# A change to a kernel

A Trainium2 kernel in raw Bass. Each change is traced through the code before it is run; then its result is given, and at the end why.

## The inputs

From the reference program:

~~~python
D_MODEL = 1024
BATCH = 1
SEQ = 512
DEPTH = 1
HEAD_DIM = 64
HEADS_PER_GROUP = 4
DILATION_GROUPS = ((128, 1), (512, 4), (2048, 16))
N_GROUPS = len(DILATION_GROUPS)
N_ATTN_HEADS = N_GROUPS * HEADS_PER_GROUP
ATTN_WIDTH = N_ATTN_HEADS * HEAD_DIM
ATTN_OUT_WIDTH = HEADS_PER_GROUP * HEAD_DIM
QUERY_BLOCK = 128
CONV_WIDTH = D_MODEL // 2
CONV_KERNEL = 31
N_BRANCHES = 2
SPLIT_POINTS = (ATTN_WIDTH, 2 * ATTN_WIDTH, 3 * ATTN_WIDTH, 3 * ATTN_WIDTH + 2 * CONV_WIDTH)
IN_COLS = 3 * ATTN_WIDTH + 2 * CONV_WIDTH + N_BRANCHES * D_MODEL
N_BUCKETS = 32
MAX_DISTANCE = 2048
N_EXPERTS = 16
N_EXPERT_GROUPS = 4
EXPERTS_PER_GROUP = N_EXPERTS // N_EXPERT_GROUPS
TOP_K = 2
D_FF_EXPERT = D_MODEL
MOE_BLOCK = 128
ALPHA = (2 * DEPTH) ** 0.25
BETA = (8 * DEPTH) ** -0.25
LN_EPS = 1e-5
kernel_name = "hybrid_dilated_attn_conformer_grouped_moe_deepnorm"
_drawn_inputs = setup_inputs
def setup_inputs(seed: int = 0) -> dict:
    key = jax.random.key(seed)
    ks = jax.random.split(key, 18)
    f32 = jnp.float32
    def nrm(k, shape, fan_in, scale=1.0):
        return jax.random.normal(k, shape, f32) * (scale * fan_in ** -0.5)
    def gain(k, shape):
        return 1.0 + 0.02 * jax.random.normal(k, shape, f32)
    def small(k, shape):
        return 0.02 * jax.random.normal(k, shape, f32)
    x = jax.random.normal(ks[0], (BATCH, SEQ, D_MODEL), f32)
    w_in = nrm(ks[1], (DEPTH, D_MODEL, IN_COLS), D_MODEL)
    w_in = w_in.at[..., 2 * ATTN_WIDTH:3 * ATTN_WIDTH].multiply(BETA)
    return {
        "x": x,
        "w_in": w_in,
        "w_attn_out": nrm(ks[2], (DEPTH, ATTN_OUT_WIDTH, D_MODEL), ATTN_OUT_WIDTH),
        "w_conv_out": nrm(ks[3], (DEPTH, CONV_WIDTH, D_MODEL), CONV_WIDTH),
        "w_o": nrm(ks[4], (DEPTH, D_MODEL, D_MODEL), D_MODEL, BETA),
        "conv_w": nrm(ks[5], (DEPTH, CONV_KERNEL, CONV_WIDTH), CONV_KERNEL),
        "conv_b": small(ks[6], (DEPTH, CONV_WIDTH)),
        "conv_ln_g": gain(ks[7], (DEPTH, CONV_WIDTH)),
        "conv_ln_b": small(ks[8], (DEPTH, CONV_WIDTH)),
        "ln_mix_g": gain(ks[9], (DEPTH, D_MODEL)),
        "ln_mix_b": small(ks[10], (DEPTH, D_MODEL)),
        "expert_w_gate_up": nrm(ks[11], (DEPTH, N_EXPERTS, D_MODEL, 2 * D_FF_EXPERT), D_MODEL, BETA),
        "expert_w_down": nrm(ks[12], (DEPTH, N_EXPERTS, D_FF_EXPERT, D_MODEL), D_FF_EXPERT, BETA),
        "ln_ffn_g": gain(ks[13], (DEPTH, D_MODEL)),
        "ln_ffn_b": small(ks[14], (DEPTH, D_MODEL)),
        "router_w": nrm(ks[15], (D_MODEL, N_EXPERTS), D_MODEL),
        "rel_bias": 0.5 * jax.random.normal(ks[16], (N_BUCKETS, N_ATTN_HEADS), f32),
    }
def setup_inputs(seed=0):
    import zlib
    import numpy as np
    out = dict(_drawn_inputs(seed))
    spreads = {}
    factors = {'conv_b': 6.404,
     'conv_ln_g': 25.363,
     'conv_ln_b': 64.631,
     'ln_ffn_g': 20.876,
     'ln_ffn_b': 21.752,
     'rel_bias': 20.761,
     'ln_mix_b': 2.702,
     'w_attn_out': 3.86}
    for name, (base, spread) in spreads.items():
        noise = np.random.default_rng([zlib.crc32(name.encode()), seed]).standard_normal(out[name].shape)
        drawn = base * np.exp(spread * noise) if base else spread * noise
        out[name] = __import__('jax').numpy.asarray(drawn.astype(out[name].dtype))
    for name, factor in factors.items():
        out[name] = (out[name] * factor).astype(out[name].dtype)
    return out
~~~

## The kernel

This version passes the check below. Parts that the changes do not touch are left out, as marked.

~~~python
from contextlib import ExitStack
import math
import numpy as np
import concourse.bass as bass
from concourse import mybir
F32 = mybir.dt.float32
F32R = mybir.dt.float32r
I32 = mybir.dt.int32
ALU = mybir.AluOpType
ACT = mybir.ActivationFunctionType
AX = mybir.AxisListType
P = 128
D = 1024
S = 512
NT = S // P
KT = D // P
HD = 64
NG = 3
DIL = (1, 4, 16)
HPG = 4
GW = HPG * HD
AW = NG * GW
CW = D // 2
CT = CW // P
TAPS = 31
NBUCKET = 32
MAXDIST = 2048
NE = 16
EG = 4
FF = D
ALPHA = 2.0 ** 0.25
EPS = 1e-5
NEG = -1.0e30
GTW = 384
CH = 2048
# ... lines 36 to 42 stand in the diff
HALF = P // 2
STRIP = 32
STACK = 32 + HPG
FRONT = KT // 2
SHARE = (2, 3, 1, 1, 1, 4, 2, 6, 1, 3, 3, 3, 3, 3, 2, 2)
WIDE = 7
BY_PLACE = (0, 1, WIDE, 5, 9, 10, 11, 12, 13, 6, 14, 15, 2, 3, 4, 8)
FIXED = NE - 1
SECOND = TAB - 1
SKIP = 8 * S
STEPS = [(i, half) for i in range(FIXED) for half in ((None,) if SHARE[i] <= 3 else (0, 1))]
EXTRA = len(STEPS) - FIXED
def strips_of(i):
    return SHARE[i] if isinstance(i, int) else SHARE[FIXED]
# ... lines 57 to 65 stand in the diff
    i, half = STEPS[j]
    return SHARE[i] if half is None else SHARE[i] // 2
def gate_bank(j):
    return 0 if isinstance(j, int) and j == 0 else 3
def gates(half):
    return GU if half is None else GU // 2
def downs(half):
    return DN if half is None else DN // 2
def chunk_places():
    gate, down, at = [], [], 0
    for j, (i, half) in enumerate(STEPS):
        gate.append(at)
        at += gates(half)
        if j > 0:
            down.append(at)
            at += downs(STEPS[j - 1][1])
    return gate, down, at
GATE_AT, DOWN_AT, STATIC = chunk_places()
SPLIT = {GATE_AT[j] + c for j, (_, half) in enumerate(STEPS) if half is not None for c in range(gates(half))}
LATE = STATIC - 12 * FIXED
def mixer_chunks():
    q0, k0, v0, u0, g0 = 0, AW, 2 * AW, 3 * AW, 3 * AW + 2 * CW
    out = []
    for half in range(2):
        out += [("in", u0 + half * CC), ("in", u0 + CW + half * CC)]
    out += [("in", q0), ("in", k0), ("in", v0)]
    out += [("in", q0 + GW), ("in", k0 + GW), ("vpair", 0), ("vpair", 1)]
    out += [("in", q0 + 2 * GW), ("in", k0 + 2 * GW)]
    out += [("in", g0 + D + c * CC) for c in range(4)]
# ... lines 95 to 125 left out
    plan, at = {}, 0
# ... lines 127 to 138 left out
def build(nc, x, w_in, w_attn_out, w_conv_out, w_o, conv_w, conv_b, conv_ln_g, conv_ln_b,
# ... lines 140 to 142 left out
    with ctx:
        base = (nc.sbuf_base + 63) // 64 * 64
        KB = 1024
        def at(name, shape, dt, kb):
            return nc.alloc_sbuf_tensor_at(name, shape, dt, offset=base + int(kb * KB)).ap()
        def sem(name):
            return ctx.enter_context(nc.semaphore(name))
        xh = at("xh", [P, KT, S], F32R, 0)
        xl = at("xl", [P, KT, S], F32R, 16)
        raw_m = [at(f"raw_m{s}", [P, CH], F32, 32 + 8 * s) for s in range(RM)]
        hi_m = [at(f"hi_m{s}", [P, CH], F32R, 56 + 8 * s) for s in range(HM)]
        lo_m = [at(f"lo_m{s}", [P, CH], F32R, 72 + 8 * s) for s in range(HM)]
        qk = at("qk", [P, 2, 2, 2, S], F32, 88)
        sg0 = at("sg0", [P, KT, S], F32, 88)
        x1 = at("x1", [P, NT, D], F32, 88)
        vv = [at(f"vv{g}", [P, NT, GW], F32, (104, 108, 156)[g]) for g in range(NG)]
        bm = at("bm", [P, 2, 2, 2 * P], F32, 112)
        bm12 = at("bm12", [P, 2, 2, 2, P], F32, 116)
        sc = at("sc", [P, 2, 2, 2, 2 * P], F32, 120)
        glu = at("glu", [P, 2, S], F32, 120)
        aTh = at("aTh", [P, 2, S], F32R, 120)
        aTl = at("aTl", [P, 2, S], F32R, 124)
        pT = at("pT", [P, 2 * S], F32, 128)
        oT = at("oT", [P, NG, 2, S], F32, 132)
        sg1 = at("sg1", [P, KT, S], F32, 144)
        xt = at("xt", [P, NT, D], F32, 144)
        hg = at("hg", [P, CT, S + TAPS - 1], F32, 160)
        ctm = at("ctm", [P, NT, CW], F32, 160)
        cacc = at("cacc", [P, CT, S], F32, 168.5)
        ch = at("ch", [P, CT, S], F32R, 168.5)
        cl = at("cl", [P, CT, S], F32R, 176.5)
        cwt_rows = at("cwt_rows", [TAPS + 3, CW], F32, 132)
        btab = at("btab", [NBUCKET + 1, NG, GTW], F32, 176.5)
# ... lines 176 to 185 stand in the diff
        ye = [at(f"ye{s}", [P, D], F32, (116, 120)[s]) for s in range(2)]
        pick = at("pick", [P, 512], F32, 192.5)
        zeros = at("zeros", [P, 512], F32, 192.5)
        last_pick = at("last_pick", [P, NT, P], F32, 192.5)
        ye_last = at("ye_last", [P, 512], F32, 120)
        pe_sel = at("pe_sel", [P, 2, NT, P], F32, 128)
        wide = at("wide", [P, TAB, NE], F32, 132)
        wide2 = at("wide2", [P, TAB, NE], F32, 134)
        x1T = [at("x1T0", [P, D], F32, 128), at("x1T1", [P, D], F32, 132)]
        lgT = [at(f"lgT{s}", [P, P], F32, 136 + s / 2) for s in range(2)]
        strip = at("strip", [P, 3, 512], F32, 136)
        hT = [at(f"hT{s}", [P, 3, 4, 2, STRIP], F32, (142, 130)[s]) for s in range(2)]
        gate_diag = at("gate_diag", [P, 2, NT, P], F32, 112)
        xt_strip = [at(f"xt_strip{s}", [P, KT * (3, 6)[s] * STRIP], F32, (145, 124)[s]) for s in range(2)]
        yt = [at(f"yt{t}", [P, 2, D], F32, (0, 8, 16, 24)[t]) for t in range(NT)]
        ot = [at(f"ot{t}", [P, D], F32, 32 + 4 * t) for t in range(NT)]
        lnf = at("lnf", [P, 2, D], F32, RAW_KB[6])
        small = [194.5]
        def tiny(name, shape, dt=F32):
            n = int(np.prod(shape[1:])) * 4
            t = at(name, shape, dt, small[0])
            small[0] += (n + 31) // 32 * 32 / KB
            return t
        ident = tiny("ident", [P, P])
        upper = tiny("upper", [P, P])
        ones = tiny("ones", [P, P])
# ... lines 212 to 253 left out
        idz = tiny("idz", [P, 2])
        gidx = tiny("gidx", [P, 1], I32)
        sidx = tiny("sidx", [P, 1], I32)
        empty = tiny("empty", [P, 3 * TAB], I32)
        slots = tiny("slots", [P, 3 * TAB], I32)
        last_slots = tiny("last_slots", [P, 3], I32)
        last_at = tiny("last_at", [P, NT + 2])
        rwg = tiny("rwg", [P, KT, NE])
        lsT = at("lsT", [HPG, NG, S], F32, 112)
        lsR = at("lsR", [STACK, NG, S], F32R, 104)
        pairs_r = at("pairs_r", [STACK, 2, P], F32R, 110)
        mxT = at("mxT", [HPG, S], F32, 118)
        assert base + small[0] * KB <= nc.sbuf_usable_end, small
        ps = ctx.enter_context(nc.psum_tensor("ps", [P, 8, S], F32)).ap()
        grow = nc.dram_tensor("grow", [HPG, NG, GTW], F32).ap()
        gtab = nc.dram_tensor("gtab", [NG * HPG, P, GTW], F32).ap()
        x1n = nc.dram_tensor("x1n", [S, D], F32).ap()
        yd = nc.dram_tensor("yd", [2 * S, D], F32).ap()
        slotd = nc.dram_tensor("slotd", [P * TAB, 3], I32).ap()
        raw_in_m = [sem(f"raw_in_m{s}") for s in range(RM)]
        SHARED = {5: 1, 6: 2, 7: 0}
        raw_in = [raw_in_m[SHARED[s]] if s in SHARED else sem(f"raw_in{s}") for s in range(RE)]
        M_USES = [len(range(SHARED[s], NM, RM)) if s in SHARED else 0 for s in range(RE)]
        front_in, front_hi, front_lo = sem("front_in"), sem("front_hi"), sem("front_lo")
        hi_ready, lo_ready = sem("hi_ready"), sem("lo_ready")
        chunk_used = sem("chunk_used")
# ... lines 280 to 285 stand in the diff
        xT_done, xh_ready, xl_ready = sem("xT_done"), sem("xh_ready"), sem("xl_ready")
        gt_mm, gt_sb, grow_out, gt_out, bm_in = (sem(n) for n in ("gt_mm", "gt_sb", "grow_out", "gt_out", "bm_in"))
        mix_split = sem("mix_split")
        proj_done, proj_evac, pair_used = sem("proj_done"), sem("proj_evac"), sem("pair_used")
        glu_sig, glu_done = sem("glu_sig"), sem("glu_done")
        conv_op = sem("conv_op")
        att_s, s_add, s_max, att_exp, r_den, att_p = (sem(n) for n in
                                                      ("att_s", "s_add", "s_max", "att_exp", "r_den", "att_p"))
        att_t, pt_evac, att_o, o_evac = sem("att_t"), sem("pt_evac"), sem("att_o"), sem("o_evac")
        ln_den, lse_ready, lse_T, mixv, mix_exp, mix_F, mixc, aT_sum, aT_hi, aT_ready = (
            sem(n) for n in ("ln_den", "lse_ready", "lse_T", "mixv", "mix_exp", "mix_F", "mixc", "aT_sum", "aT_hi",
                             "aT_ready"))
        cT_done, cstat, cnorm, cb_T, c_silu, c_hi, c_ready = (
            sem(n) for n in ("cT_done", "cstat", "cnorm", "cb_T", "c_silu", "c_hi", "c_ready"))
        sig1, sig0 = sem("sig1"), sem("sig0")
        mcv, mga, merged_sum, m_hi, m_ready = (sem(n) for n in ("mcv", "mga", "merged_sum", "m_hi", "m_ready"))
        xr_in, wo_done, wo_used, lnv, x1_ready = (
            sem(n) for n in ("xr_in", "wo_done", "wo_used", "lnv", "x1_ready"))
        x1_T, x1T_sb, logits, rv, r_exp, sel_ready, rank_mm, tables = (
            sem(n) for n in ("x1_T", "x1T_sb", "logits", "rv", "r_exp", "sel_ready", "rank_mm", "tables"))
        newton, residual = sem("newton"), sem("residual")
        lg_strips, lg_sb = sem("lg_strips"), sem("lg_sb")
        ln1_scaled, ln1_gain = sem("ln1_scaled"), sem("ln1_gain")
        rwv, rw_sum, nmr_ready = sem("rwv"), sem("rw_sum"), sem("nmr_ready")
        row_T, row_sb, x1n_out = (sem(n) for n in ("row_T", "row_sb", "x1n_out"))
        diag_ready, sum_ready, fin_last, hT_moved = (
            sem(n) for n in ("diag_ready", "sum_ready", "fin_last", "hT_moved"))
        pool_set, lnf_in = sem("pool_set"), sem("lnf_in")
# ... lines 314 to 329 left out
        wgu_v = expert_w_gate_up.rearrange("a e (k p) c -> (a e) k p c", p=P)
        wgh_v = expert_w_gate_up.rearrange("a e (j k p) (t h c) -> (a e) h j p k t c", p=P, k=2, t=2, h=2)
        wdn_v = expert_w_down.rearrange("a e (c k p) n -> (a e) c p k n", p=P, k=2)
# ... lines 333 to 351 left out
        def rows_of(i):
            n = slots_of(i)
            flat = xt_strip[i % 2] if isinstance(i, int) else xt_strip[1]
            return flat[:, 0:KT * n].rearrange("p (k c) -> p k c", c=n)
# ... lines 356 to 364 left out
        def landed(p):
            s = ring_slot(p)
            return 16 * (M_USES[s] + sum(1 + (q in SPLIT) for q in range(p + 1) if ring_slot(q) == s))
        block = ctx.enter_context(nc.Block())
        @block.sync
        def _(sp):
            def fetch(slot, src):
                dst = raw_e[slot]
                if len(src.shape) == 3:
                    dst = dst.rearrange("p (k c) -> p k c", k=2)
                sp.dma_start(dst, src).then_inc(raw_in[slot], 16)
            def fetch_half(slot, src):
                dst = raw_e[slot].rearrange("p (k t c) -> p k t c", k=2, t=2)
                for k in range(2):
                    sp.dma_start(dst[:, k], src[:, k]).then_inc(raw_in[slot], 16)
            def gate_source(e, half, c):
                if isinstance(e, int):
                    return wgu_v[e, c] if half is None else wgh_v[e, half, c]
                if half is None:
                    return wgu_v[bass.ds(e, 1)].rearrange("a c p n -> (a c) p n")[c]
                return wgh_v[bass.ds(e, 1)].rearrange("a h j p k t c -> (a h) j p k t c")[half][c]
            def down_source(e, c):
                return wdn_v[e, c] if isinstance(e, int) else wdn_v[bass.ds(e, 1)].rearrange(
                    "a c p k n -> (a c) p k n")[c]
            def load(p, src):
                sp.wait_ge(chunk_used, freed_by(p) + 1)
                if p in SPLIT:
                    fetch_half(ring_slot(p), src)
                else:
                    fetch(ring_slot(p), src)
# ... lines 395 to 400 stand in the diff
            for n in range(NM):
                if n >= RM:
# ... lines 403 to 439 stand in the diff
                i, half = STEPS[j]
                if i == len(ids):
                    ids.append(sp.value_load(eti[0:1, i:i + 1], min_val=0, max_val=NE - 1))
                for c in range(gates(half)):
                    load(GATE_AT[j] + c, gate_source(ids[i], half, c))
                before, part = STEPS[j - 1]
                for c in range(downs(part)):
                    load(DOWN_AT[j - 1] + c, down_source(ids[before], DN // 2 * (part or 0) + c))
            sp.wait_ge(tables, 2)
            nblk = sp.value_load(eti[0:1, TAB:TAB + 1], min_val=0, max_val=MAXOV) + NE
            with sp.Fori(FIXED, nblk) as i:
                cur = sp.value_load(eti[0:1, bass.ds(i, 1)], min_val=0, max_val=NE - 1)
                prev = sp.value_load(eti[0:1, bass.ds(i - 1, 1)], min_val=0, max_val=NE - 1)
                for c in range(GU):
                    load_late(i * 12 + LATE + c, c, gate_source(cur, None, c))
                for c in range(DN):
                    load_late(i * 12 + LATE + GU + c, GU + c, down_source(prev, c))
            final = sp.value_load(eti[0:1, bass.ds(nblk - 1, 1)], min_val=0, max_val=NE - 1)
            for c in range(DN):
                load_late(nblk * 12 - 4 + c, c, down_source(final, c))
            sp.wait_ge(chunk_used, nblk * 12 - 9)
            for j, v in enumerate((ln_ffn_g, ln_ffn_b)):
                sp.dma_start(lnf[:, j], bass.AP(v.tensor, 0, [[0, P], [1, D]])).then_inc(lnf_in, 16)
            sp.wait_ge(y_out[0], FIXED // 2 * 16)
            sp.wait_ge(y_out[1], FIXED // 2 * 16)
            sp.wait_ge(y_late, (nblk - FIXED) * 16)
            sp.wait_ge(second, 32)
            for t in range(NT):
                sp.dma_start(yt[t], yd_v[t]).then_inc(token_in[t], 16)
            for t in range(NT):
                if t < NT - 1:
                    sp.wait_ge(fin_ready, t + 1)
                else:
                    sp.wait_ge(fin_last, 1)
                sp.dma_start(out_v[t], ot[t]).then_inc(out_st, 16)
            sp.wait_ge(out_st, 16 * NT)
        @block.gpsimd
        def _(pool):
            pool.memset(ones, 1.0).then_inc(pool_set, 1)
            pool.memset(zeros, 0.0).then_inc(pool_set, 1)
# ... lines 480 to 484 left out
            pool.dma_start(btab, c_bucket).then_inc(tab_in, 16)
            pool.dma_start(relb[0:NBUCKET], rel_bias).then_inc(tab_in, 16)
            pool.wait_ge(gt_sb, NG)
            pool.dma_start(grow, gsb).then_inc(grow_out, 16)
            pool.wait_ge(grow_out, 16)
            for g in range(NG):
                pool.dma_start(bass.AP(gtab.tensor, g * HPG * P * GTW, [[GTW, P], [P * GTW, HPG], [1, GTW]]),
                               bass.AP(grow.tensor, g * GTW, [[0, P], [NG * GTW, HPG], [1, GTW]])).then_inc(gt_out, 16)
            pool.wait_ge(gt_out, 16 * NG)
            for a in range(2):
                pool.dma_start(bm[:, a], bass.AP(gtab.tensor, a * P * GTW + P - 1,
                                                     [[GTW - 1, P], [2 * P * GTW, 2], [1, 2 * P]])
                               ).then_inc(bm_in, 16)
                for g in (1, 2):
                    pool.dma_start(bm12[:, g - 1, a], bass.AP(gtab.tensor, (HPG * g + a) * P * GTW + 2 * P - 1,
                                                             [[GTW - 1, P], [2 * P * GTW, 2], [1, P]])).then_inc(bm_in, 16)
            pool.wait_ge(pool_set, 2)
            pool.dma_start(upper, c_square[1]).then_inc(small_in, 16)
            pool.dma_start(iota, c_square[2]).then_inc(small_in, 16)
            pool.dma_start(cst, c_square[3]).then_inc(small_in, 16)
            pool.dma_start(spair, c_square[4, 0:2 * HPG, :].rearrange("(h m) c -> h m c", m=2)).then_inc(small_in, 16)
            pool.dma_start(rw, router_w.rearrange("(k p) e -> p k e", p=P)).then_inc(small_in, 16)
            pool.dma_start(gb, ln_mix_columns).then_inc(small_in, 16)
            for t in range(2 * NT):
                pool.dma_start(yd[t * P:(t + 1) * P].rearrange("p (h c) -> p h c", h=2),
# ... lines 510 to 516 stand in the diff
            for t in range(NT):
                pool.wait_ge(ln1_scaled, t + 1)
                pool.dma_start(x1n_v[t], x1[:, t]).then_inc(x1n_out, 16)
            def fetch_rows(dst, index, table, done):
                pool.indirect_dma_start(dst, None, table, bass.IndirectOffsetOnAxis(index, 0),
                                        bounds_check=S - 1, oob_is_err=False).then_inc(done, 16)
            def store_rows(index, src, done):
                pool.indirect_dma_start(yd, bass.IndirectOffsetOnAxis(index, 0), src, None,
                                        bounds_check=2 * S - 1, oob_is_err=False).then_inc(done, 16)
            def gather(i):
                n = min(slots_of(i), P)
                if i >= 3:
                    pool.wait_ge(xe_T, i - 2)
                fetch_rows(xe[i % 2][0:n], slots[0:n, 3 * i:3 * i + 1], x1n, xe_in[i % 2])
                if i == WIDE:
                    pool.wait_ge(chunk_used, DOWN_AT[0] + DN)
                    fetch_rows(xe2, slots[0:HALF, 3 * SECOND:3 * SECOND + 1], x1n, second)
            def scatter(i):
                n = min(slots_of(i), P)
                pool.wait_ge(ye_ready, i + 1)
                store_rows(slots[0:n, 3 * i + 1:3 * i + 2], ye[i % 2][0:n], y_out[i % 2])
                if i == WIDE:
                    store_rows(slots[0:HALF, 3 * SECOND + 1:3 * SECOND + 2], ye2, second)
                elif i == WIDE + 1:
                    pool.wait_ge(second, 32)
                    pool.dma_start(lnm, bass.AP(ln_mix_g.tensor, 0, [[0, P], [1, D]])).then_inc(ln_in, 16)
# ... lines 543 to 553 stand in the diff
                for k in range(2):
                    pool.indirect_dma_start(slotd, bass.IndirectOffsetOnAxis(dsti[:, k, t:t + 1], 0), rows[:, t, k], None,
                                            bounds_check=P * TAB - 1, oob_is_err=False).then_inc(slots_out, 16)
# ... lines 557 to 562 stand in the diff
                scatter(i - 1)
            scatter(FIXED - 2)
            pool.wait_ge(tables, 2)
            nblk = pool.value_load(eti[0:1, TAB:TAB + 1], min_val=0, max_val=MAXOV) + NE
            pool.wait_ge(y_out[0], FIXED // 2 * 16)
            pool.sem_inc(ye_free, 1)
            def store_last(i, copies):
                pool.tensor_copy(sidx[0:HALF], slots[0:HALF, bass.ds(3 * i + 1, 1)]).then_inc(pidx, 1)
                pool.wait_ge(ye_ready, i + 1)
                pool.sem_inc(steps_begun, 1)
                pool.wait_ge(pidx, copies)
                pool.sem_inc(steps_begun, 1)
                store_rows(sidx[0:HALF], ye[0][0:HALF], y_late)
                pool.wait_ge(y_late, (i - FIXED + 2) * 16)
                pool.sem_inc(ye_free, 1)
            for side in range(2):
                pool.dma_start(last_slots[side * HALF:(side + 1) * HALF],
                               slotd.rearrange("(s i) c -> i s c", s=P)[bass.ds(nblk - 1, 1), 0:HALF]
                               .rearrange("a s c -> (a s) c")).then_inc(last_in, 16)
            with pool.Fori(FIXED, nblk) as i:
                pool.wait_ge(xe_T, i)
                pool.sem_inc(steps_begun, 1)
                pool.tensor_copy(gidx[0:HALF], slots[0:HALF, bass.ds(3 * i + 3, 1)]).then_inc(pidx, 1)
                pool.wait_ge(pidx, (i - FIXED) * 2 + 1)
                pool.sem_inc(steps_begun, 1)
                fetch_rows(xe[1][0:HALF], gidx[0:HALF], x1n, xe_late)
# ... lines 589 to 591 left out
        def _(pe):
# ... lines 593 to 597 left out
            pe.wait_ge(pool_set, 1)
# ... lines 599 to 653 left out
            def values_half(i, part):
                n = PAIR + part
# ... lines 656 to 658 left out
                for kk in range(4):
                    k = 4 * part + kk
# ... lines 661 to 663 left out
                for kk in range(4):
                    k = 4 * part + kk
# ... lines 666 to 675 left out
            for s in range(58):
# ... lines 677 to 703 left out
                if s == 24:
                    pe.wait_ge(rwv, 4)
                    pe.wait_ge(pool_set, 1)
# ... lines 707 to 770 left out
                elif s < 42:
                    cols = slice((s % 2) * P, (s % 2 + 1) * P)
                    parts = (range(0, FRONT), range(FRONT, KT)) if s == 0 else (range(KT),)
                    for part in parts:
                        if part[0] == FRONT:
                            pe.wait_ge(hi_ready, 1)
                        for k in part:
                            if s == 0:
                                pe.wait_ge(xl_ready, k + 1)
                            with_hi(ps[:, bank], h_[:, k, cols], xh[:, k], h_[:, k, cols], xl[:, k], k == 0)
                        if part[-1] < KT - 1:
# ... lines 782 to 784 left out
                        for k in part:
                            mm = with_lo(ps[:, bank], l_[:, k, cols], xh[:, k], k == KT - 1)
                elif s < 50:
                    if s == 42:
                        pe.wait_ge(c_ready, CT)
                    cols = slice((s - 42) % 4 * P, ((s - 42) % 4 + 1) * P)
                    for k in range(CT):
                        with_hi(ps[:, bank], h_[:, k, cols], ch[:, k], h_[:, k, cols], cl[:, k], k == 0)
                    if first:
                        pe.wait_ge(lo_ready, n + 1)
                    for k in range(CT):
                        mm = with_lo(ps[:, bank], l_[:, k, cols], ch[:, k], k == CT - 1)
                else:
                    if s == 50:
                        pe.wait_ge(aT_ready, 2)
                    cols = slice((s - 50) * P, (s - 49) * P)
                    for k in range(2):
                        with_hi(ps[:, bank], h_[:, k, cols], aTh[:, k], h_[:, k, cols], aTl[:, k], k == 0)
                    if first:
                        pe.wait_ge(lo_ready, n + 1)
                    for k in range(2):
                        mm = with_lo(ps[:, bank], l_[:, k, cols], aTh[:, k], k == 1)
# ... lines 807 to 825 left out
            for place, (c, t) in enumerate(order):
# ... lines 827 to 856 left out
                elif t == NT - 1:
                    mm.then_inc(wo_used, 1)
# ... lines 859 to 895 left out
                for b in range(4):
                    mm = pe.transpose(ps[:, 7, b * P:(b + 1) * P], pick[:, b * P:(b + 1) * P], ident)
                mm.then_inc(row_T, 1)
            def lookup():
                pe.wait_ge(sel_blk, 2)
                for t in range(NT):
                    mm = pe.matmul(ps[:, 4, 0:2], pe_sel[:, 1, t], vt[:, t], start=(t == 0), stop=(t == NT - 1))
                mm.then_inc(idx_mm, 1)
            def transpose_rows(i, done):
                n = min(slots_of(i), P)
                if not (isinstance(done, int) and done == 0):
                    pe.wait_ge(hT_ready, done)
                if isinstance(i, int):
                    pe.wait_ge(xe_in[i % 2], (i + 1) // 2 * 16)
                else:
                    pe.wait_ge(xe_late, (i - FIXED) * 16)
                    pe.sem_inc(steps_begun, 1)
                src = xe[i % 2] if isinstance(i, int) else xe[1]
                for k in range(KT):
                    mm = pe.transpose(ps[:, 6 + k // 4, k % 4 * n:(k % 4 + 1) * n], src[0:n, k * P:(k + 1) * P],
                                      ident[0:n, 0:n])
                if isinstance(i, int) and i == WIDE:
                    pe.wait_ge(second, 16)
                    for k in range(KT):
                        mm = pe.transpose(ps[:, 5, k * HALF:(k + 1) * HALF], xe2[:, k * P:(k + 1) * P],
# ... lines 921 to 931 stand in the diff
                    for g in range(strips_of(i)):
                        for s in range(4):
                            at_ = slice(s * STRIP, (s + 1) * STRIP)
                            col = k % 2 * D + s * 256
                            mm = pe.matmul(ps[at_, bank + g // 2, g % 2 * 256:(g % 2 + 1) * 256],
                                           xt[:, k, g * STRIP:(g + 1) * STRIP], w[:, col:col + 256],
                                           start=(k == 0 and g % 2 == 0), stop=(k == KT - 1), skip_group_check=True)
                mm.then_inc(chunk_used, 1)
            def down_chunk(i, c, w, h):
                for g in range(strips_of(i)):
                    for k in range(2):
                        for o in range(2):
                            at_ = slice((2 * k + o) * STRIP, (2 * k + o + 1) * STRIP)
                            kk = 2 * c + k
                            mm = pe.matmul(ps[at_, g], h[:, g, kk % 4, kk // 4],
                                           w[k][:, o * 512:(o + 1) * 512],
                                           start=(c == 0), stop=(c == DN - 1))
                mm.then_inc(chunk_used, 1)
            def last_down_chunk(c, w, h):
                for k in (2 * c, 2 * c + 1):
                    for g in range(SHARE[FIXED]):
                        for s in range(4):
                            at_ = slice(s * STRIP, (s + 1) * STRIP)
                            col = k % 2 * D + s * 256
                            mm = pe.matmul(ps[at_, 0, g * 256:(g + 1) * 256], h[:, g, k % 4, k // 4],
                                           w[:, col:col + 256], start=(k == 0 and g == 0), stop=(k == KT - 1),
                                           skip_group_check=True)
                mm.then_inc(chunk_used, 1)
            def half_down_chunk(i, half, c, w, h):
                for k in (2 * c, 2 * c + 1):
                    for g in range(strips_of(i)):
                        for s in range(4):
                            at_ = slice(s * STRIP, (s + 1) * STRIP)
                            col = k % 2 * D + s * 256
                            mm = pe.matmul(ps[at_, g // 2, g % 2 * 256:(g % 2 + 1) * 256],
                                           h[:, g // 2, g % 2 * 2 + k % 2, k // 2], w[:, col:col + 256],
                                           start=(half == 0 and k == 0 and g % 2 == 0), stop=(half == 1 and k == 3),
                                           skip_group_check=True)
                mm.then_inc(chunk_used, 1)
            def transpose_hidden(j, rows):
                pe.wait_ge(he_ready, j + 1)
                pe.wait_ge(xt_ready, rows)
                if not isinstance(j, int):
                    pe.sem_inc(steps_begun, 1)
                for g in range(banks_of(j)):
                    for b in range(4):
                        mm = pe.transpose(ps[:, 6 + g // 2, (g % 2 * 4 + b) * HALF:(g % 2 * 4 + b + 1) * HALF],
                                          strip[HALF:P, g, b * P:(b + 1) * P], ident[HALF:P, HALF:P])
                mm.then_inc(he_T, 1)
            def first_block():
                pick_rows()
                lookup()
# ... lines 984 to 991 stand in the diff
            def gate_up(j):
                i, half = STEPS[j]
                pe.wait_ge(xt_ready, i)
                if j > 1:
                    pe.wait_ge(he_ready, j)
                for c in range(gates(half)):
                    p = GATE_AT[j] + c
# ... lines 999 to 1005 stand in the diff
                    transpose_rows(i + 1, j)
            def down(j):
                i, half = STEPS[j]
                pe.wait_ge(hT_ready, j + 1)
                if i > 0 and half != 1:
                    pe.wait_ge(ye_ready, i)
# ... lines 1012 to 1018 stand in the diff
                        pe.wait_ge(raw_in[slot], landed(p))
                        parts = [raw_e[slot][:, 0:D], raw_e[slot][:, D:]]
                    if half is None:
                        down_chunk(i, c, parts, hT[j % 2])
                    else:
                        half_down_chunk(i, half, c, raw_e[slot], hT[j % 2])
                    if c == downs(half) - 2 and j + 1 < len(STEPS):
                        following, part = STEPS[j + 1]
                        transpose_hidden(j + 1, following if part == 0 else following + 1)
            USES = [M_USES[s] + sum(1 + (q in SPLIT) for q in range(STATIC) if ring_slot(q) == s)
                    for s in range(RE)]
            def late_gate_up(i):
                pe.wait_ge(xt_ready, i)
# ... lines 1032 to 1038 stand in the diff
                pe.wait_ge(ye_ready, i)
                if following is not None:
                    pe.wait_ge(hT_moved, following - FIXED + 1)
                    pe.sem_inc(steps_begun, 1)
                for c in range(DN):
                    pe.wait_ge(raw_in[first + c], (nth + USES[first + c]) * 16)
                    last_down_chunk(c, raw_e[first + c], h)
                    if following is not None and c == DN - 2:
                        transpose_hidden(following + EXTRA, following + 1)
            first_block()
            transpose_hidden(0, 1)
            for j in range(1, len(STEPS)):
                gate_up(j)
                down(j - 1)
            pe.wait_ge(tables, 2)
            nblk = pe.value_load(eti[0:1, TAB:TAB + 1], min_val=0, max_val=MAXOV) + NE
            with pe.Fori(FIXED, nblk) as i:
                late_gate_up(i)
                late_down(i - 1, GU, i - FIXED + 1, hT[0], i)
            def add_residual(t):
                for half in range(2):
                    pe.matmul(ps[:, SUM_BANK[t] + half], ident, x1[:, t, half * 512:(half + 1) * 512],
                              start=True, stop=False)
            pe.wait_ge(residual, NT)
            pe.wait_ge(hT_ready, nblk + EXTRA)
            add_residual(0)
            pe.wait_ge(ye_ready, nblk - 1)
            for c in range(DN):
                pe.wait_ge(raw_in[c], (nblk - FIXED + 1 + USES[c]) * 16)
                last_down_chunk(c, raw_e[c], hT[1])
# ... lines 1069 to 1092 left out
        def _(act):
            def cut(n):
# ... lines 1095 to 1099 left out
                elif n >= HM:
                    act.wait_ge(wo_used, n - HM - 23)
# ... lines 1102 to 1262 left out
            def silu(j, used):
                act.wait_ge(chunk_used, used)
                if not (isinstance(j, int) and j == 0):
                    act.wait_ge(he_T, j)
                n, bank = banks_of(j), gate_bank(j)
                act.activation(strip[HALF:P, 0:n], ps[0:HALF, bank:bank + n], ACT.Silu).then_inc(silu_done, 1)
            def rows(i):
                act.wait_ge(xe_T, i)
                n = min(slots_of(i), P)
                dst = rows_of(i)
# ... lines 1273 to 1280 left out
            def output(i, used):
                n = strips_of(i)
                act.wait_ge(chunk_used, used)
# ... lines 1284 to 1306 left out
            def turned():
                act.wait_ge(row_T, 2)
                for k in range(KT):
                    col = k % 4 * P + k // 4 * n0
                    ins = act.activation(rows_of(0)[:, k], ps[:, 7, col:col + n0], ACT.Identity,
# ... lines 1312 to 1318 left out
            silu(0, GU)
            for j in range(1, len(STEPS)):
# ... lines 1321 to 1324 left out
                before, part = STEPS[j - 1]
                if part != 0:
                    output(before, DOWN_AT[j - 1] + downs(part))
            act.wait_ge(tables, 2)
            nblk = act.value_load(eti[0:1, TAB:TAB + 1], min_val=0, max_val=MAXOV) + NE
            with act.Fori(FIXED, nblk) as i:
                silu(i + EXTRA, i * 12 + LATE + GU)
                rows(i + 1)
                output(i - 1, i * 12 + LATE + GU + DN)
            act.activation(warm, cst[:, 36:37], ACT.Sqrt)
            act.wait_ge(chunk_used, nblk * 12)
# ... lines 1336 to 1348 left out
        def _(dve):
# ... lines 1350 to 1426 left out
            for s in range(59):
# ... lines 1428 to 1450 left out
                if s == 26:
                    dve.wait_ge(rw_sum, 1)
                    dve.tensor_scalar(rsum[:, 0], ps[:, 7, 0:NE], 1.0 / D, None, ALU.mult).then_inc(rwv, 1)
# ... lines 1454 to 1660 left out
            def table_entries(first, n):
                at_ = iota[:, first:first + n].unsqueeze(2).to_broadcast([P, n, NE])
                part = wide[:, 0:n]
                link(dve.tensor_tensor(part, pos.unsqueeze(1).to_broadcast([P, n, NE]), at_, ALU.is_equal))
                link(dve.tensor_tensor(part, part, ids16.unsqueeze(1).to_broadcast([P, n, NE]), ALU.mult))
                link(dve.tensor_reduce(etf[:, first:first + n], part, AX.X, ALU.add))
# ... lines 1667 to 1694 left out
            def multiply(j):
                n, bank = banks_of(j), gate_bank(j)
# ... lines 1697 to 1705 left out
            def output(i, used=None):
# ... lines 1707 to 1710 left out
                else:
                    dve.wait_ge(chunk_used, used)
# ... lines 1713 to 1766 left out
            for j in range(1, len(STEPS)):
                multiply(j)
                hidden(j)
                before, part = STEPS[j - 1]
                if part != 0:
# ... lines 1772 to 1779 left out
            with dve.Fori(FIXED, nblk) as i:
                multiply(i + EXTRA)
                hidden(i + EXTRA)
                output(i - 1, i * 12 + LATE + GU + DN)
# ... lines 1784 to 1794 left out
            dve.wait_ge(chunk_used, nblk * 12)
# ... lines 1796 to 1834 left out
    for place, at in enumerate(BY_PLACE):
# ... lines 1836 to 1868 left out
def kernel(**inputs):
# ... lines 1870 to 1879 left out
    args.append(nc.dram_tensor("out_0", (1, S, D), F32, kind="ExternalOutput").ap())
# ... lines 1881 to 1883 left out
~~~

## The check

Each version is built for the chip and then run in the instruction-level simulator with its race detector on. The run must end, and the outputs must be finite and agree with the reference within bounds. A version can fail by a data race, a semaphore race, a deadlock, NaN or inf, wrong values, a read of memory that it has not written, or a refusal by the build. The simulator fills memory that was never written with NaN and refuses most reads of bytes that still belong to an earlier tile.

## Change 1, to the kernel above

~~~diff
--- before.py
+++ after.py
@@ -36,7 +36,8 @@
 CC = CH // KT
 RM, HM = 3, 2
 RE = 16
-AHEAD = 2
+AHEAD = 4
+EARLY = (0, 1, 16, 17)
 GU, DN = 8, 4
 TAB = 32
 MAXOV = TAB - 1 - NE
@@ -57,9 +58,9 @@
 def slots_of(i):
     return STRIP * strips_of(i)
 def ring_slot(p):
-    return (p - AHEAD) % RE if p >= RE + AHEAD else p if p < RE else None
+    return None if p in EARLY else (p - sum(q < p for q in EARLY)) % RE
 def freed_by(p):
-    return p - RE if p >= 2 * RE + AHEAD else p - RE - AHEAD
+    return max(q for q in range(p) if ring_slot(q) == ring_slot(p))
 def banks_of(j):
     if not isinstance(j, int):
         return SHARE[FIXED]
@@ -176,10 +177,12 @@
         gsb = at("gsb", [HPG, NG, GTW], F32, 181.5)
         lnm = at("lnm", [P, D], F32, 112)
         csil = at("csil", [P, 2, S], F32, 128)
-        RAW_KB = (184.5, 160, 168.5, 176.5, 152, 40, 48, 32, 56, 72, 64, 80, 0, 8, 16, 24)
+        RAW_KB = (184.5, 160, 168.5, 176.5, 152, 40, 48, 32, 0, 16, 56, 72, 64, 80, 8, 24)
         raw_e = [at(f"raw_e{s}", [P, CH], F32, RAW_KB[s]) for s in range(RE)]
         raw_0 = at("raw_0", [P, CH], F32, 112)
         raw_1 = [at(f"raw_1{k}", [P, D], F32, (120, 148)[k]) for k in range(2)]
+        gate_0 = at("gate_0", [P, CH], F32, 137)
+        gate_1 = [at(f"gate_1{k}", [P, D], F32, (104, 124)[k]) for k in range(2)]
         xe = [at(f"xe{s}", [P, D], F32, (104, 108)[s]) for s in range(2)]
         xe2 = at("xe2", [HALF, D], F32, 112)
         ye2 = at("ye2", [HALF, D], F32, 112)
@@ -280,6 +283,7 @@
         token_in = [sem(f"token_in{t}") for t in range(NT)]
         sq_in, tab_in, cw_in, ln_in, small_in = (sem(n) for n in
                                                        ("sq_in", "tab_in", "cw_in", "ln_in", "small_in"))
+        gate_in = sem("gate_in")
         cleared, ahead_in, yd_clear, last_in, last_ready = (
             sem(n) for n in ("cleared", "ahead_in", "yd_clear", "last_in", "last_ready"))
         cw_T, cw_ready = sem("cw_T"), sem("cw_ready")
@@ -395,6 +399,8 @@
             def load_late(p, slot, src):
                 sp.wait_ge(chunk_used, p - 11)
                 fetch(slot, src)
+            early = [wgu_v[0, c] for c in range(GU)] + [wgu_v[1, c] for c in range(GU)]
+            early += [wdn_v[0, c] for c in range(DN)]
             sp.dma_start(ident, c_square[0]).then_inc(sq_in, 16)
             for t in range(NT):
                 sp.dma_start(xt[:, t], x_v[:, t]).then_inc(token_in[t], 16)
@@ -403,37 +409,42 @@
                     sp.wait_ge(lo_ready, n - RM + 1)
                 if n == 12:
                     sp.wait_ge(gt_out, 16 * NG)
-                    fetch(0, wgu_v[0, 0])
+                    fetch(0, early[2])
                 if n == 23:
                     sp.wait_ge(cb_T, CT)
-                    fetch(1, wgu_v[0, 1])
+                    fetch(1, early[3])
                 elif n == NM - 1:
                     sp.wait_ge(proj_done, 50)
-                    fetch(2, wgu_v[0, 2])
-                    fetch(3, wgu_v[0, 3])
+                    fetch(2, early[4])
+                    fetch(3, early[5])
                 dst, src = in_tiles(raw_m[n % RM], n), mixer_source(n)
                 if n == 0:
                     sp.dma_start(dst[:, 0:FRONT], src[:, 0:FRONT]).then_inc(front_in, 16)
                     dst, src = dst[:, FRONT:], src[:, FRONT:]
                 sp.dma_start(dst, src).then_inc(raw_in_m[n % RM], 16)
-            early = [wgu_v[0, c] for c in range(GU)] + [wgu_v[1, c] for c in range(GU)]
+            def fetch_ring(slot):
+                fetch(slot, early[[p for p in range(RE + AHEAD) if ring_slot(p) == slot][0]])
             sp.wait_ge(m_ready, KT)
-            fetch(4, early[4])
+            fetch_ring(4)
+            sp.dma_start(gate_0, early[0]).then_inc(gate_in, 16)
             sp.wait_ge(proj_done, 58)
-            sp.dma_start(raw_0.rearrange("p (k c) -> p k c", k=2), wdn_v[0, 0]).then_inc(ahead_in, 16)
             for k in range(2):
-                sp.dma_start(raw_1[k], wdn_v[0, 1][:, k]).then_inc(ahead_in, 16)
+                sp.dma_start(gate_1[k], early[1][:, k * D:(k + 1) * D]).then_inc(gate_in, 16)
+            sp.dma_start(raw_0.rearrange("p (k c) -> p k c", k=2), early[16]).then_inc(ahead_in, 16)
+            for k in range(2):
+                sp.dma_start(raw_1[k], early[17][:, k]).then_inc(ahead_in, 16)
             for slot in (5, 6, 7):
                 sp.wait_ge(lo_ready, NM - 7 + slot)
-                fetch(slot, early[slot])
+                fetch_ring(slot)
+            sp.wait_ge(wo_used, 2)
+            for slot in (8, 9):
+                fetch_ring(slot)
             sp.wait_ge(wo_used, 3)
-            for slot in (8, 9):
-                fetch(slot, early[slot])
+            for slot in (10, 11):
+                fetch_ring(slot)
             sp.wait_ge(wo_done, NT)
-            for slot in range(10, RE):
-                fetch(slot, early[slot])
-            for c in range(AHEAD, DN):
-                load(DOWN_AT[0] + c, down_source(0, c))
+            for slot in range(12, RE):
+                fetch_ring(slot)
             sp.wait_ge(tables, 1)
             ids = [0, 1]
             for j in range(2, len(STEPS)):
@@ -510,7 +521,6 @@
                                zeros.unsqueeze(1).to_broadcast([P, 2, 512])).then_inc(yd_clear, 16)
             pool.wait_ge(m_ready, KT)
             pool.dma_start(x1, x_v).then_inc(xr_in, 16)
-            pool.memset(xe[0], 0.0).then_inc(pool_set, 1)
             pool.memset(xe[1], 0.0).then_inc(pool_set, 1)
             pool.wait_ge(cleared, 2)
             pool.dma_start(slotd.rearrange("(s i) c -> s (i c)", s=P), empty).then_inc(slots_clear, 16)
@@ -543,11 +553,13 @@
                 elif i == WIDE + 3:
                     pool.wait_ge(ln1_gain, NT)
                     pool.dma_start(lnm, bass.AP(ln_mix_b.tensor, 0, [[0, P], [1, D]])).then_inc(ln_in, 16)
-            pool.wait_ge(pool_set, 4)
+            pool.wait_ge(pool_set, 3)
             pool.wait_ge(yd_clear, 16 * 2 * NT)
             pool.wait_ge(x1n_out, 16 * NT)
             pool.wait_ge(idv, 4)
             fetch_rows(xe[1], gidx, x1n, xe_in[1])
+            pool.wait_ge(chunk_used, 2)
+            pool.memset(xe[0], 0.0).then_inc(pool_set, 1)
             pool.wait_ge(slots_clear, 16)
             pool.wait_ge(dest_ready, 1)
             for t in range(NT):
@@ -557,6 +569,7 @@
             pool.wait_ge(slots_out, 16 * 2 * NT)
             pool.dma_start(slots, slotd.rearrange("(s i) c -> s (i c)", s=P)).then_inc(slots_in, 16)
             pool.wait_ge(slots_in, 16)
+            pool.wait_ge(pool_set, 4)
             gather(2)
             for i in range(1, FIXED - 1):
                 gather(i + 2)
@@ -921,11 +934,12 @@
                                           ident[0:HALF, 0:HALF])
                 mm.then_inc(xe_T, 1)
             def gate_chunk(i, c, w, xt, bank):
+                cols = [part[:, q * 512:(q + 1) * 512] for part in w for q in range(4 // len(w))]
                 for g in range(strips_of(i)):
                     for s in range(4):
                         at_ = slice(s * STRIP, (s + 1) * STRIP)
                         mm = pe.matmul(ps[at_, bank + g], xt[:, c, g * STRIP:(g + 1) * STRIP],
-                                       w[:, s * 512:(s + 1) * 512], start=(c == 0), stop=(c == GU - 1))
+                                       cols[s], start=(c == 0), stop=(c == GU - 1))
                 mm.then_inc(chunk_used, 1)
             def half_gate_chunk(i, c, w, xt, bank):
                 for k in (2 * c, 2 * c + 1):
@@ -984,8 +998,13 @@
                 turn_rows()
                 for c in range(GU):
                     pe.wait_ge(row_sb, c // 2 + 2)
-                    pe.wait_ge(raw_in[c], landed(c))
-                    gate_chunk(0, c, raw_e[c], rows_of(0), gate_bank(0))
+                    if c < 2:
+                        pe.wait_ge(gate_in, (16, 48)[c])
+                        w = [gate_0] if c == 0 else gate_1
+                    else:
+                        pe.wait_ge(raw_in[ring_slot(c)], landed(c))
+                        w = [raw_e[ring_slot(c)]]
+                    gate_chunk(0, c, w, rows_of(0), gate_bank(0))
                     if c == GU - 3:
                         pe.wait_ge(row_sb, KT // 2 + 1)
                         transpose_rows(1, 0)
@@ -999,7 +1018,7 @@
                     slot = ring_slot(p)
                     pe.wait_ge(raw_in[slot], landed(p))
                     if half is None:
-                        gate_chunk(i, c, raw_e[slot], rows_of(i), gate_bank(j))
+                        gate_chunk(i, c, [raw_e[slot]], rows_of(i), gate_bank(j))
                     else:
                         half_gate_chunk(i, c, raw_e[slot], rows_of(i), gate_bank(j))
                 if half != 0:
@@ -1012,7 +1031,7 @@
                 for c in range(downs(half)):
                     p = DOWN_AT[j] + c
                     slot = ring_slot(p)
-                    if j == 0 and c < AHEAD:
+                    if p in EARLY:
                         pe.wait_ge(ahead_in, 48)
                         parts = [raw_0[:, 0:D], raw_0[:, D:]] if c == 0 else raw_1
                     else:
@@ -1032,7 +1051,7 @@
                 pe.wait_ge(he_ready, i + EXTRA)
                 for c in range(GU):
                     pe.wait_ge(raw_in[c], (i - FIXED + USES[c] + 1) * 16)
-                    gate_chunk(i, c, raw_e[c], rows_of(i), gate_bank(i))
+                    gate_chunk(i, c, [raw_e[c]], rows_of(i), gate_bank(i))
                 transpose_rows(i + 1, i + EXTRA)
             def late_down(i, first, nth, h, following=None):
                 pe.wait_ge(hT_ready, i + EXTRA + 1)
~~~

### Trace

1. The hunks in order.
   - `AHEAD` becomes 4, and `EARLY = (0, 1, 16, 17)` is added.
   - `ring_slot` and `freed_by` are redefined over positions.
   - `RAW_KB` is permuted for slots 8 to 15. `gate_0` (137 KB) and `gate_1` (104, 124 KB) are added.
   - Semaphore `gate_in` is added.
   - SP's early fetches change order. Slots 8 and 9 now follow `wo_used` 2, and 12 to 15 follow `wo_done`.
   - The Pool memset of `xe[0]` moves behind `chunk_used` 2, and the `pool_set` waits become 3 and then 4.
   - `gate_chunk` takes a list of parts.
   - `first_block` reads `gate_0` and `gate_1`. The callers and `down` are adjusted.

2. Ring numbers. Positions 2..15 give slots 0..13, 18 and 19 give 14 and 15, and 20 gives 0. `DOWN_AT[0]` is 16, so `early` has 20 entries. `fetch_ring(4)` picks `early[6]` and `fetch_ring(15)` picks `early[19]`. The direct fetches `early[2..5]` go to slots 0..3, which agrees. `load(20)` waits for `freed_by` = 2, so `chunk_used` 3. A middle position, 36, has slot 0 and predecessor 20. `landed(2)` is 16, and the `None` positions never match a slot. This holds.

3. Does the late loop still match the ring? There are 17 steps, with 120 gate chunks and 56 down chunks, so `STATIC` = 176 and `LATE` = -4. Slot (164-4)%16 = 0, so positions 164..175 fill slots 0..11. `load_late(176, 0)` waits `chunk_used` 165, exactly the use of 164. `load_late(184, 8)` waits 173, the use of 172. The fit is exact and closed.

4. Slots 8 and 9 now lie at 0 and 16 KB, where `yt[0]` and `yt[2]` are loaded at the end. Their last late reads are positions nblk*12-8 and nblk*12-7. SP's `chunk_used` wait, nblk*12-9, is too small by itself. SP also waits `y_late, (nblk - FIXED) * 16`. That store follows `ye_ready` for block nblk-2, and its `output` waits `chunk_used` nblk*12-4. That closes the read before the `yt` load. `lnf` at slot 6 (48 KB) last serves position nblk*12-10, which the nblk*12-9 wait covers.

5. Slot 8 at 0..8 KB covers `xh[:, 0:4]`, and slot 9 covers `xl[:, 0:4]`. Both load after `wait_ge(wo_used, 2)`. This is safe if the output projection consumes two k tiles per chunk. The deciding matmul operands are in the omitted lines 827 to 856, so no fault is established. Slots 10 and 11 take 56 and 72 KB after `wo_used` 3, the places slots 8 and 9 had before. Slots 12..15 (64, 80, 8, 24) wait for `wo_done`.

6. `gate_0` covers 137..145 KB. `lgT` ends at 137, and `xt_strip[0]` covers 145..148. `oT` ends at 144, and `sg1` and `xt` begin at 144. The fetch follows `m_ready, KT`. The printed fetch of slot 4 at 152 KB, also inside `sg1`, uses that same wait, and the merge that reads the gates feeds `m_ready`. `strip` (136..142) and `hT[0]` (142..145) are written after all eight gate chunks: `silu(0, GU)` waits `chunk_used` 8. These overlaps close.

7. `gate_1[0]` covers 104..108 KB, the same bytes as `xe[0]`. `gate_1[1]` covers 124..128, over `aTl` and then `xt_strip[1]`. The loads wait `proj_done` 58, after the last `aTl` matmul. `rows(1)` writes `xt_strip[1]` only after `xe_T`, whose transpose PE issues at c = 5. The Trainium skill's TensorE page says matmuls complete in program order, so chunk 1 has finished. The `xe[0]` memset waits `chunk_used` 2, and `gather(2)` waits `pool_set` 4. Both directions are ordered.

8. Can the new Pool wait lock? Before it, Pool has already issued the x1 load, the `x1n` stores and the `xe[1]` gather. In the printed PE code, chunk 1 needs `gate_in` 48 and `row_sb`. The printed ACT `turned` needs `row_T`, and SP needs projection counts. None needs the later slot-table scatter. Counts on `pool_set` are ones 1, zeros 2, `xe[1]` 3, `xe[0]` 4, so the wait for 3 does protect the `xe[1]` gather.

9. Operands of `gate_chunk`. `[gate_0]` gives four 512-column slices. `gate_1` gives two slices from each of two 1024-column parts, in column order. The output still goes to the same bank and quadrants in the same order. The source `early[1][:, k * D:(k + 1) * D]` is [128, 1024], equal to each destination. `down` finds 16 and 17 in `EARLY`, and c selects `raw_0` or `raw_1`.

10. Now `gate_in`. SP issues `sp.dma_start(gate_0, early[0]).then_inc(gate_in, 16)`, waits only `proj_done, 58`, then issues two `gate_1` DMAs on the same semaphore, 16 each. PE waits `(16, 48)[c]`. The 48 is the total of all three and is sound. What guarantees that the 16 comes from `gate_0`?

11. `proj_done` counts PE projections and says nothing about the `gate_0` transfer. No printed SP wait on `gate_in` lies between the DMAs. All three can therefore be in flight, and 10 increments from `gate_0` plus 6 from `gate_1[0]` meet the wait. The Trainium skill's DMA page states that completion is not FIFO per issuing engine, and warns that two in-flight DMAs sharing a semaphore can satisfy a wait before the first has landed. Being first on the SP queue does not close this.

12. Could PE's earlier waits supply the order? `row_sb` and the `first_block` waits come from x1 and routing work, none of which observes `gate_in` in the printed lines. In time `gate_0` will usually have landed long before, but no edge proves it. The neighbouring `ahead_in` wait uses its full total, 48, and differs in exactly this respect.

13. Weighing: ring order, late slots, overlays and the Pool wait hold on the printed lines. The slot 8 and 9 overlay rests on omitted operands. The ambiguous wait for 16 on `gate_in` is present in every run's ordering graph, whether or not the timing spoils data. The forecast is a report of a semaphore race at chunk 0, ahead of any value error. The remaining chance is that the detector treats the SP DMAs as ordered.

Verdict before the run: it fails with a semaphore race (chance of passing: 27 in 100).

### Result

The version failed with a semaphore race.

~~~text
SemaphoreRace: PE (I-3975) waits for semaphore $131 gate_in >= 16, which can be met by SP (I-266) (incremented it to 16) and also by SP (I-269) (incremented it to 48): on hardware the wait may pass after either.
~~~

## Trying a fix

Steps 10 and 11 found this. $131 is `gate_in`; PE (I-3975) is the chunk 0 wait for 16, SP (I-266) the `gate_0` load, SP (I-269) the second `gate_1` load, reaching 48. The `gate_1` increments must be ordered after `gate_0`'s; an SP wait supplies that.

~~~diff
--- before.py
+++ after.py
@@ -429,4 +429,5 @@
             sp.dma_start(gate_0, early[0]).then_inc(gate_in, 16)
             sp.wait_ge(proj_done, 58)
+            sp.wait_ge(gate_in, 16)
             for k in range(2):
                 sp.dma_start(gate_1[k], early[1][:, k * D:(k + 1) * D]).then_inc(gate_in, 16)
~~~

SP issues the `gate_1` loads only after `gate_in` holds all 16 of `gate_0`, so PE's 16 has one source, and 48 remains the total. The new wait cannot lock: its only producer is already issued and depends on nothing later. `ahead_in` is waited for only at its full 48. What remains is a fault the first report hid, chiefly slots 8 and 9 after `wo_used` 2, which rest on left-out operands, or overlays at 104 and 137 KB. Chance of passing: 84 in 100.

The patched version passed the check.

The run confirms that `sp.wait_ge(gate_in, 16)` ends the race; on a chip the patched version was not run. The patch cures the fault. It no longer lets `gate_0` and `gate_1` be in flight together, and every later SP load is ordered after `gate_0` as well. The sentence that the `gate_1` increments must be ordered after `gate_0`'s is stricter than the rule: ordering them after PE's wait for 16 would also be safe, and a semaphore of its own for `gate_0` would need no such order. The check asked for no further change, and the slot 8 and 9 doubt is settled for the simulator only.

## Why change 1 failed

The deciding rule comes from the message and from the Trainium skill's DMA page: completion is not FIFO per issuing engine, and two in-flight DMAs that share a semaphore can pass a wait before the first has landed. Before the change, chunks 0 and 1 came through `fetch(0, ...)` and `fetch(1, ...)`, each on its own `raw_in` semaphore. With the shared semaphore a chip could multiply by a partly landed `gate_0`; no run printed here shows such a stale read.

The trace in hindsight. The forecast before the run was right and by the right cause. Steps 10 and 11 decided it and hold, and step 12 added that no printed PE wait observes the transfer. The recount agrees: 17 steps, 120 gate and 56 down chunks, `STATIC` 176, `LATE` -4. Step 5 rested on operands in left-out lines, and step 8 in part on left-out waits before chunk 0. The patched version keeps the ring, the overlays and the moved memset and passes, which settles those doubts for the simulator only.

To carry over. When several DMAs share one semaphore, check every wait for less than their total. Each increment that the wait does not count must be ordered after the wait, or after the increments that it does count; otherwise the wait does not identify which transfer landed.
